# A change to a kernel

A Trainium2 kernel in Tile. Each change is traced through the code before it is run; then its result is given, and at the end why.

## The inputs

From the reference program:

~~~python
D_MODEL = 1024
BATCH = 1
SEQ = 256
DEPTH = 1
DEC_BATCH = 1
DEC_SEQ = 1024
PAST_LEN = 256
GRID_W = 64
MIX_WIDTH = D_MODEL
CONV_WIDTH = MIX_WIDTH // 2
SSD_WIDTH = MIX_WIDTH - CONV_WIDTH
SSD_HEAD_DIM = 64
SSD_HEADS = SSD_WIDTH // SSD_HEAD_DIM
SSD_GROUPS = 2
HEADS_PER_GROUP = SSD_HEADS // SSD_GROUPS
D_STATE = 128
CHUNK = 128
KSIZE = 3
D_FF = 2816
N_MOD = 6
EPS = 1e-6
SSD_CONV_CH = SSD_WIDTH + 2 * SSD_GROUPS * D_STATE
D_IN_PROJ = 3 * CONV_WIDTH + 2 * SSD_WIDTH + 2 * SSD_GROUPS * D_STATE + 2 * SSD_HEADS
kernel_name = "hybrid_shortconv_ssd_convffn_diffusion_step"
_drawn_inputs = setup_inputs
def setup_inputs(seed: int = 0) -> dict:
    key = jax.random.key(seed)
    ks = jax.random.split(key, 32)
    f32 = jnp.float32
    nrm = lambda k, shp, s: jax.random.normal(k, shp, f32) * s
    dt0 = jnp.exp(jax.random.uniform(ks[14], (DEPTH, 2, SSD_HEADS), f32, np.log(1e-3), np.log(1e-1)))
    return {
        "x_prompt": nrm(ks[0], (BATCH, SEQ, D_MODEL), 1.0),
        "x_sample": nrm(ks[1], (DEC_BATCH, DEC_SEQ, D_MODEL), 1.0),
        "state_ssd_fwd": nrm(ks[2], (DEC_BATCH, DEPTH, SSD_HEADS, SSD_HEAD_DIM, D_STATE), 0.5),
        "state_ssd_bwd": nrm(ks[3], (DEC_BATCH, DEPTH, SSD_HEADS, SSD_HEAD_DIM, D_STATE), 0.5),
        "c": nrm(ks[4], (DEC_BATCH, D_MODEL), 1.0),
        "c_ctx": nrm(ks[5], (D_MODEL,), 1.0),
        "g_norm1": 1.0 + nrm(ks[6], (DEPTH, D_MODEL), 0.02),
        "g_norm2": 1.0 + nrm(ks[7], (DEPTH, D_MODEL), 0.02),
        "w_ada": nrm(ks[8], (DEPTH, D_MODEL, N_MOD * D_MODEL), 0.5 * D_MODEL ** -0.5),
        "b_ada": nrm(ks[9], (DEPTH, N_MOD * D_MODEL), 0.02),
        "w_in": nrm(ks[10], (DEPTH, D_MODEL, D_IN_PROJ), D_MODEL ** -0.5),
        "w_conv_short": nrm(ks[11], (DEPTH, KSIZE, CONV_WIDTH), KSIZE ** -0.5),
        "w_conv_ssd": nrm(ks[12], (DEPTH, KSIZE, SSD_CONV_CH), KSIZE ** -0.5),
        "b_conv_ssd": nrm(ks[13], (DEPTH, SSD_CONV_CH), 0.02),
        "dt_bias": jnp.log(jnp.expm1(dt0)),
        "a_log": jnp.log(jax.random.uniform(ks[15], (DEPTH, 2, SSD_HEADS), f32, 1.0, 16.0)),
        "d_skip": 1.0 + nrm(ks[16], (DEPTH, SSD_HEADS), 0.1),
        "g_ssd_norm": 1.0 + nrm(ks[17], (DEPTH, SSD_WIDTH), 0.02),
        "w_out": nrm(ks[18], (DEPTH, MIX_WIDTH, D_MODEL), MIX_WIDTH ** -0.5),
        "w_up": nrm(ks[19], (DEPTH, D_MODEL, 2 * D_FF), D_MODEL ** -0.5),
        "w_ffn_conv": nrm(ks[20], (DEPTH, KSIZE, KSIZE, 2 * D_FF), KSIZE ** -1.0),
        "b_ffn_conv": nrm(ks[21], (DEPTH, 2 * D_FF), 0.02),
        "w_down": nrm(ks[22], (DEPTH, D_FF, D_MODEL), D_FF ** -0.5),
        "g_final": 1.0 + nrm(ks[23], (D_MODEL,), 0.02),
    }
def setup_inputs(seed=0):
    import zlib
    import numpy as np
    out = dict(_drawn_inputs(seed))
    spreads = {}
    factors = {'g_norm2': 8.0, 'd_skip': 3.871, 'g_ssd_norm': 8.0, 'b_ffn_conv': 8.0, 'g_final': 2.9}
    for name, (base, spread) in spreads.items():
        noise = np.random.default_rng([zlib.crc32(name.encode()), seed]).standard_normal(out[name].shape)
        drawn = base * np.exp(spread * noise) if base else spread * noise
        out[name] = __import__('jax').numpy.asarray(drawn.astype(out[name].dtype))
    for name, factor in factors.items():
        out[name] = (out[name] * factor).astype(out[name].dtype)
    return out
~~~

## The kernel

This version passes the check below.

~~~python
import numpy as np
import concourse.bass as bass
import concourse.tile as tile
from concourse import mybir
F32 = mybir.dt.float32
F32R = mybir.dt.float32r
AF = mybir.ActivationFunctionType
ALU = mybir.AluOpType
PSUM = bass.MemoryType.PSUM
DRAM = bass.MemoryType.DRAM
P = 128
D = 1024
KT = D // P
TP, TS = 256, 1024
TT = TP + TS
L = 128
NH = 8
HD = 64
N_IN = 24
N_FF = 22
GW = 64
EPS = 1e-6
TA = TP + 7 * GW
TB = TT - TA
OA = TP + 6 * GW
OB = TT - OA
GROUPS = [4, 4, 4, 4, 3, 3]
N_LOOP = 3
N_BOUND = 4
_SM = [("g1", 8), ("g2", 8), ("gf", 8), ("wcs", 12), ("wcx", 24), ("bcx", 8), ("dsk", 4),
       ("gsd", 4), ("wff", 44 * 9), ("bff", 44), ("bada", 48), ("cc", 16)]
def _sm_offsets():
    out, o = {}, 0
    for n, w in _SM:
        out[n] = (o, o + w)
        o += w
    return out, o
SMO, SMW = _sm_offsets()
class Norm:
    pass
def body(nc, tc, A):
    cnt = [0]
    def T(pool, shape, tag, bufs, dt=F32):
        cnt[0] += 1
        return pool.tile(list(shape), dt, tag=tag, bufs=bufs, name=f"{tag}_{cnt[0]}")
    def open_pool(name, side="left", **kw):
        g = tc.tile_pool(name=name, bufs=1, side=side, **kw)
        return g, g.__enter__()
    def close_pool(g):
        g.__exit__(None, None, None)
    act = nc.scalar.activation
    V = nc.vector
    dma = nc.sync.dma_start
    def tt(out, a, b, op, eng=None):
        (eng or V).tensor_tensor(out=out, in0=a, in1=b, op=op)
    def stt(out, a, s, b, op0, op1):
        V.scalar_tensor_tensor(out=out, in0=a, scalar=s, in1=b, op0=op0, op1=op1)
    def ts(out, a, s1, s2, op0, op1):
        V.tensor_scalar(out=out, in0=a, scalar1=s1, scalar2=s2, op0=op0, op1=op1)
    g_dr, dr = open_pool("dr", space=DRAM)
    g_con, con = open_pool("con")
    g_wst, wst = open_pool("wst")
    sm = T(con, [P, SMW], "sm", 1)
    wff0, wff1 = SMO["wff"]
    dma(sm[:, wff1:], A["sm"][:, wff1:])
    dma(sm[:, 0:wff0], A["sm"][:, 0:wff0])
    def smv(n):
        a, b = SMO[n]
        return sm[:, a:b]
    cst = T(con, [P, 128 + 40], "cst", 1)
    dma(cst, A["cst"][:, : 128 + 40])
    ident = cst[:, 0:128]
    sel = cst[:, 128:168]
    rows = T(con, [40, 2], "rows", 1)
    dma(rows, A["rows"])
    ones = T(con, [P, P], "ones", 1)
    V.memset(ones, 1.0)
    epsc = T(con, [P, 1], "epsc", 1)
    V.memset(epsc, EPS)
    arow = T(con, [40, 1], "arow", 1)
    act(arow, rows[:, 0:1], AF.Exp)
    ts(arow, arow, -1.0, None, ALU.mult, ALU.bypass)
    sc = T(con, [P, KT, 32], "sc", 1)
    V.memset(sc, 0.0)
    act(sc[:, :, 0:2], smv("cc").rearrange("p (k v) -> p k v", v=2), AF.Silu)
    mod = T(con, [P, 48, 2], "mod", 1)
    aff = T(con, [P, 2, KT, 2], "aff", 1)
    g_hs, hsp = open_pool("hsp", side="right")
    g_cv, cv = open_pool("cv", side="right")
    g_xy, xy = open_pool("xy", side="right")
    g_sd, sd = open_pool("sd")
    g_nrm, nrm = open_pool("nrm")
    g_ps, ps = open_pool("ps1", space=PSUM)
    def pacc():
        return T(ps, [P, 1024], "acc", 2)
    def pst():
        return T(ps, [P, 512], "yp", 1)
    def psa():
        return T(ps, [P, 512], "sa", 3)
    def wload(src, lo_eng, raw=None):
        if raw is None:
            raw = T(wst, [P, KT, P], "raw", 2)
        dma(raw, src)
        hi = T(wst, [P, KT, P], "whi", 3, F32R)
        act(hi, raw, AF.Copy)
        lo = T(wst, [P, KT, P], "wlo", 3, F32R)
        tt(lo, raw, hi.bitcast(F32), ALU.subtract, lo_eng)
        return hi, lo
    def mm3(outs, wh, wl, n):
        for k in range(n):
            for o, rh, rl in outs:
                nc.tensor.matmul(o, wh[:, k, :], rh(k), start=k == 0, stop=False)
            for o, rh, rl in outs:
                nc.tensor.matmul(o, wh[:, k, :], rl(k), start=False, stop=False)
            for o, rh, rl in outs:
                mm = nc.tensor.matmul(o, wl[:, k, :], rh(k), start=False, stop=k == n - 1)
        return mm
    def ada(cc, wt):
        pt = [psa(), psa()]
        for k in range(KT):
            w = wt()
            dma(w, A["w_ada"][k * P:(k + 1) * P, (cc - 2) * 1024:(cc - 1) * 1024])
            q = 32 * (k % 4)
            for i in range(2):
                nc.tensor.matmul(pt[i][q:q + 32, :], sc[:, k, :], w[:, i * 512:(i + 1) * 512],
                                 start=k < 4, stop=k >= 4, skip_group_check=True,
                                 tile_position=(0, q))
        for i in range(2):
            s = T(cv, [P, 1024], "cv", 4)
            act(s[:, 0:512], pt[i], AF.Copy)
            tp = psa()
            for b in range(4):
                nc.tensor.transpose(tp[:, b * P:(b + 1) * P], s[:, b * P:(b + 1) * P], ident)
            b0 = cc * 8 + i * 4
            V.tensor_reduce(out=mod[:, b0:b0 + 4, :],
                            in_=tp.rearrange("p (b g v) -> p b v g", b=4, g=4)[:, :, 0:2, :],
                            axis=mybir.AxisListType.X, op=ALU.add)
            tt(mod[:, b0:b0 + 4, :], mod[:, b0:b0 + 4, :],
               smv("bada")[:, b0:b0 + 4].unsqueeze(2).broadcast_to([P, 4, 2]), ALU.add)
    def make_aff(i, blk, g):
        stt(aff[:, i], mod[:, blk * 8:(blk + 1) * 8, :], 1.0,
            smv(g).unsqueeze(2).broadcast_to([P, KT, 2]), ALU.add, ALU.mult)
    def col(blk, k, v):
        return mod[:, blk * 8 + k, v:v + 1]
    def after(a, b):
        tc.add_manual_dep(a.ins, b.ins.name, mybir.DependencyInfo(
            mybir.DependencyClass.NoSync, mybir.DependencyReason.DATA), reason="table order")
    def lnexp_table(prev):
        t = nc.scalar.preload_act_table_set("natural_log_exp_and_others")
        after(t, prev)
        return t
    def rstd(out, acc_ap, n, psf, width, prev, behind=None):
        tab = lnexp_table(prev)
        for a in range(0, n, 512):
            b = min(n, a + 512)
            pp = psf()
            mm = nc.tensor.matmul(pp[:, 0:b - a], ones, acc_ap[:, a:b], start=True, stop=True)
            if behind is not None:
                after(mm, behind)
            ln = act(out[:, a:b], pp[:, 0:b - a], AF.Ln, scale=1.0 / width, bias=epsc)
            after(ln, tab)
        return act(out, out, AF.Exp, scale=-0.5)
    xT = A["xT"]
    xp = [T(cv, [P, 4, TP], "xl", 2) for _ in range(2)]
    for q in range(2):
        dma(xp[q], xT[:, 4 * q:4 * q + 4, 0:TP])
    accp = T(cv, [P, 4, TP], "cv", 4)
    sqp = T(cv, [P, 4, TP], "cv", 4)
    act(accp, xp[0], AF.Square)
    act(sqp, xp[1], AF.Square)
    tt(accp, accp, sqp, ALU.add)
    tt(accp[:, 0:2], accp[:, 0:2], accp[:, 2:4], ALU.add)
    pr_p = pst()
    for i in range(2):
        nc.tensor.matmul(pr_p[:, 0:TP], ones, accp[:, i], start=i == 0, stop=i == 1)
    xs = [T(nrm, [P, TS], "x", 8) for _ in range(KT)]
    pr_s = [psa(), psa()]
    for k in range(KT):
        dma(xs[k], xT[:, k, TP:TT])
        q = T(cv, [P, TS], "cv", 4)
        sq = act(q, xs[k], AF.Square)
        if k < 6 and k % 2 == 0:
            qe = q
            continue
        if k < 6:
            tt(q, q, qe, ALU.add)
        for i in range(2):
            nc.tensor.matmul(pr_s[i], ones, q[:, i * 512:(i + 1) * 512], start=k == 1, stop=k == KT - 1)
    tab = lnexp_table(sq)
    rp = T(cv, [P, TP], "cv", 4)
    rs = T(cv, [P, TS], "cv", 4)
    for r, a, b, src in ((rp, 0, TP, pr_p[:, 0:TP]), (rs, 0, 512, pr_s[0]), (rs, 512, TS, pr_s[1])):
        after(act(r[:, a:b], src, AF.Ln, scale=1.0 / D, bias=epsc), tab)
        act(r[:, a:b], r[:, a:b], AF.Exp, scale=-0.5)
    for q in range(2):
        tt(xp[q], xp[q], rp.unsqueeze(1).broadcast_to([P, 4, TP]), ALU.mult)
    wdt = T(sd, [P, KT, 32], "wdt", 1)
    dma(wdt, A["w_dt"])
    hp_hi = [T(sd, [P, 4, TP], "bc", 4, F32R) for _ in range(2)]
    hp_lo = [T(sd, [P, 4, TP], "bc", 4, F32R) for _ in range(2)]
    hs_hi, hs_lo = [], []
    modv = mod.rearrange("p (b k) v -> p b k v", k=KT)
    badav = smv("bada").rearrange("p (b k) -> p b k", k=KT)
    def ada_block(k):
        wa = [T(xy, [P, 4, 2 * P], "xs", 4) for _ in range(2)]
        for i in range(2):
            dma(wa[i], A["w_ad1"][k, i])
        pm = psa()
        for j in range(KT):
            q = 32 * (j % 4)
            nc.tensor.matmul(pm[q:q + 32, 0:2 * P], sc[:, j, :], wa[j // 4][:, j % 4, :],
                             start=j < 4, stop=j >= 4, skip_group_check=True, tile_position=(0, q))
        s = T(cv, [P, 2 * P], "cv", 4)
        act(s, pm[:, 0:2 * P], AF.Copy)
        tp = pst()
        for b in range(2):
            nc.tensor.transpose(tp[:, b * P:(b + 1) * P], s[:, b * P:(b + 1) * P], ident)
        V.tensor_reduce(out=modv[:, 0:2, k],
                        in_=tp[:, 0:2 * P].rearrange("p (b g v) -> p b v g", b=2, g=4)[:, :, 0:2, :],
                        axis=mybir.AxisListType.X, op=ALU.add)
        tt(modv[:, 0:2, k], modv[:, 0:2, k], badav[:, 0:2, k].unsqueeze(2).broadcast_to([P, 2, 2]),
           ALU.add)
        ts(aff[:, 0, k], modv[:, 1, k], 1.0, smv("g1")[:, k:k + 1], ALU.add, ALU.mult)
    pps = []
    ada_block(0)
    for k in range(KT):
        raw = T(wst, [P, N_LOOP, P], "raw", 2)
        dma(raw, A["w_l"][k])
        wh = T(wst, [P, N_LOOP, P], "whi", 3, F32R)
        act(wh, raw, AF.Copy)
        wl = T(wst, [P, N_LOOP, P], "wlo", 3, F32R)
        tt(wl, raw, wh.bitcast(F32), ALU.subtract, nc.gpsimd)
        if k < KT - 1:
            ada_block(k + 1)
        x = xs[k]
        tt(x, x, rs, ALU.mult)
        hi = T(hsp, [P, TS], "h", 16, F32R)
        act(hi, x, AF.Identity, scale=aff[:, 0, k, 1:2], bias=col(0, k, 1))
        ts(x, x, aff[:, 0, k, 1:2], col(0, k, 1), ALU.mult, ALU.add)
        lo = T(hsp, [P, TS], "h", 16, F32R)
        tt(lo, x, hi.bitcast(F32), ALU.subtract)
        hs_hi.append(hi)
        hs_lo.append(lo)
        if k == 0:
            pps = [[pp[:, 0:512], pp[:, 512:1024]] for pp in (pacc(), pacc())]
            pps.append([psa(), psa()])
            pps = pps[:N_LOOP]
        for t, pp in enumerate(pps):
            for n, (wt, ht) in enumerate(((wh, hi), (wh, lo), (wl, hi))):
                for i in range(2):
                    nc.tensor.matmul(pp[i], wt[:, t, :], ht[:, i * 512:(i + 1) * 512],
                                     start=k == 0 and n == 0, stop=k == KT - 1 and n == 2)
        q, i = k // 4, k % 4
        act(hp_hi[q][:, i], xp[q][:, i], AF.Identity, scale=aff[:, 0, k, 0:1], bias=col(0, k, 0))
        ts(xp[q][:, i], xp[q][:, i], aff[:, 0, k, 0:1], col(0, k, 0), ALU.mult, ALU.add)
        if i == 3:
            tt(hp_lo[q], xp[q], hp_hi[q].bitcast(F32), ALU.subtract, nc.gpsimd)
    def dtmm(h, n):
        pd = [psa() for _ in range(0, n, 512)]
        for k in range(KT):
            q = 32 * (k % 4)
            for a in range(0, n, 512):
                b = min(n, a + 512)
                nc.tensor.matmul(pd[a // 512][q:q + 32, 0:b - a], wdt[:, k, :], h(k)[:, a:b],
                                 start=k < 4, stop=k >= 4, skip_group_check=True,
                                 tile_position=(0, q))
        return pd
    class S:
        pass
    sets = []
    for name, t0, n, v in (("p", 0, TP, 0), ("s", TP, TS, 1)):
        s = S()
        s.name, s.t0, s.T, s.v, s.nc, s.n = name, t0, n, v, n // L, 0
        s.chunks = [(a, min(a + 512, n)) for a in range(0, n, 512)]
        s.csd = T(dr, [2, 2, 4, n], f"csd{name}", 1)
        s.sbd = T(dr, [s.nc, P, 512], f"sbd{name}", 1)
        sets.append(s)
    SP, SS = sets
    oad = T(dr, [4, 2, P, TT], "oad", 1)
    zd = T(dr, [4, P, TT], "zd", 1)
    last_mm = []
    def proj(s, m, lo_eng):
        s.n += 1
        wh, wl = wload(A["w_in"][m], lo_eng, T(nrm, [P, KT, P], "x", 8) if s.name == "p" else None)
        pp = pacc()
        outs = []
        for a, b in s.chunks:
            outs.append((pp[:, a:b], (lambda k, a=a, b=b: s.hi(k)[:, a:b]),
                         (lambda k, a=a, b=b: s.lo(k)[:, a:b])))
        last_mm.append(mm3(outs, wh, wl, KT))
        return pp[:, 0:s.T]
    def conv1d_sb(out, u, w, n):
        stt(out[:, 1:n], u[:, 0:n - 1], w[0], out[:, 1:n], ALU.mult, ALU.add)
        stt(out[:, 0:n - 1], u[:, 1:n], w[2], out[:, 0:n - 1], ALU.mult, ALU.add)
    def xbc(s, i, out, lo_eng):
        w = [smv("wcx")[:, i * 3 + t:i * 3 + t + 1] for t in range(3)]
        b = smv("bcx")[:, i:i + 1]
        if s.name == "s" and i < N_LOOP:
            u = pps[i]
            for c in range(2):
                act(out[:, c * 512:(c + 1) * 512], u[c], AF.Identity, scale=w[1], bias=b)
            stt(out[:, 1:513], u[0], w[0], out[:, 1:513], ALU.mult, ALU.add)
            stt(out[:, 513:TS], u[1][:, 0:511], w[0], out[:, 513:TS], ALU.mult, ALU.add)
            stt(out[:, 0:511], u[0][:, 1:512], w[2], out[:, 0:511], ALU.mult, ALU.add)
            stt(out[:, 511:TS - 1], u[1], w[2], out[:, 511:TS - 1], ALU.mult, ALU.add)
        else:
            pp = proj(s, 16 + i, lo_eng)
            act(out, pp, AF.Identity, scale=w[1], bias=b)
            conv1d_sb(out, pp, w, s.T)
        act(out, out, AF.Silu)
    def zproj(s, j, lo_eng):
        pp = proj(s, 12 + j, lo_eng)
        z = T(cv, [P, s.T], "xl", 2)
        act(z, pp, AF.Copy)
        dma(zd[j, :, s.t0:s.t0 + s.T], z)
    def outa(s, j, lo_eng):
        n = s.T
        w = [smv("wcs")[:, j * 3 + t:j * 3 + t + 1] for t in range(3)]
        p1 = proj(s, j, lo_eng)
        u = T(cv, [P, n], "cv", 4)
        act(u, p1, AF.Copy)
        p2 = proj(s, 8 + j, lo_eng)
        tt(u, p2, u, ALU.mult)
        v = T(cv, [P, n], "cv", 4)
        act(v, u, AF.Copy, scale=w[1])
        conv1d_sb(v, u, w, n)
        p3 = proj(s, 4 + j, lo_eng)
        tt(v, p3, v, ALU.mult)
        hi = T(cv, [P, n], "xl", 2, F32R)
        act(hi, v, AF.Copy)
        lo = T(cv, [P, n], "xl", 2, F32R)
        tt(lo, v, hi.bitcast(F32), ALU.subtract)
        dma(oad[j, 0, :, s.t0:s.t0 + n], hi.bitcast(F32))
        dma(oad[j, 1, :, s.t0:s.t0 + n], lo.bitcast(F32))
    def dtstage(s, pd):
        n = s.T
        d4 = T(cv, [P, n], "cv", 4)
        for a, b in s.chunks:
            act(d4[:, a:b], pd[a // 512][:, 0:b - a], AF.Copy)
        v = T(cv, [40, n], "cv", 4)
        for a, b in s.chunks:
            p2 = psa()
            nc.tensor.matmul(p2[0:40, 0:b - a], sel, d4[:, a:b], start=True, stop=True)
            vi = act(v[:, a:b], p2[0:40, 0:b - a], AF.Identity, bias=rows[:, 1:2])
        tab = lnexp_table(vi)
        u = T(cv, [40, n], "cv", 4)
        stt(u, v, -1.0, v, ALU.mult, ALU.min)
        after(act(u, u, AF.Exp), tab)
        w = T(cv, [40, n], "cv", 4)
        V.tensor_scalar(out=w, in0=u, scalar1=1.0, scalar2=None, op0=ALU.add)
        lw = T(cv, [40, n], "cv", 4)
        act(lw, w, AF.Ln)
        stt(u, w, -1.0, u, ALU.add, ALU.subtract)
        act(w, lw, AF.Exp, scale=-1.0)
        tt(u, u, w, ALU.mult)
        tt(lw, lw, u, ALU.subtract)
        stt(v, v, 0.0, lw, ALU.max, ALU.add)
        da = u
        V.tensor_scalar(out=da, in0=v, scalar1=arow, scalar2=None, op0=ALU.mult)
        rm = w
        rm3 = rm.rearrange("p (c l) -> p c l", l=L)
        V.memset(rm, 1.0)
        V.memset(rm3[0:32, :, 0:1], 0.0)
        V.memset(rm3[32:40, :, L - 1:L], 0.0)
        cs = lw
        V.tensor_tensor_scan(out=cs, data0=rm, data1=da, initial=0.0, op0=ALU.mult, op1=ALU.add)
        V.tensor_tensor_scan(out=cs[32:40, ::-1], data0=rm[32:40, ::-1], data1=da[32:40, ::-1],
                             initial=0.0, op0=ALU.mult, op1=ALU.add)
        dma(s.csd[:, 0], cs[0:8, :])
        dma(s.csd[:, 1], cs[32:40, :])
        V.tensor_scalar(out=v, in0=v, scalar1=1e-37, scalar2=None, op0=ALU.max)
        act(v, v, AF.Ln)
        tt(v, v, cs, ALU.subtract)
        ce = T(sd, [40, s.nc], f"ce{s.name}", 1)
        cs3 = cs.rearrange("p (c l) -> p c l", l=L)
        V.tensor_copy(ce[0:32, :], cs3[0:32, :, L - 1])
        V.tensor_copy(ce[32:40, :], cs3[32:40, :, 0])
        e2 = u
        tt(e2.rearrange("p (c l) -> p c l", l=L), v.rearrange("p (c l) -> p c l", l=L),
           ce.unsqueeze(2).broadcast_to([40, s.nc, L]), ALU.add)
        act(e2, e2, AF.Exp)
        s.tok = T(sd, [P, s.nc, 2, 40], f"tok{s.name}", 1)
        for c0 in range(0, s.nc, 4):
            cn = min(4, s.nc - c0)
            tp = psa()
            for c in range(cn):
                for i, src in enumerate((v, e2)):
                    o = (c * 2 + i) * 40
                    nc.tensor.transpose(tp[:, o:o + 40], src[:, (c0 + c) * L:(c0 + c + 1) * L],
                                        ident[0:40, 0:40])
            act(s.tok[:, c0:c0 + cn].rearrange("p c i r -> p (c i r)"), tp[:, 0:cn * 80], AF.Copy)
        dg = T(cv, [40, 8, 40], "cv", 4)
        for i in range(s.nc):
            V.tensor_scalar(out=dg[:, i, :], in0=ident[0:40, 0:40], scalar1=ce[:, i:i + 1],
                            scalar2=None, op0=ALU.mult)
        pdx = psa()
        nc.tensor.matmul(pdx[:, 0:s.nc * 40], ones[0:40, :],
                         dg[:, 0:s.nc].rearrange("p c r -> p (c r)"), start=True, stop=True)
        s.dec = T(sd, [P, s.nc, 40], f"dec{s.name}", 1)
        act(s.dec.rearrange("p c r -> p (c r)"), pdx[:, 0:s.nc * 40], AF.Exp)
    sw = [None]
    def tok_major(s, c, want_raw, r0):
        cl = slice(c * L, (c + 1) * L)
        xt = psa()
        for j in range(4):
            nc.tensor.transpose(xt[:, j * P:(j + 1) * P], s.X[j][:, cl], ident)
        bt = psa()
        for g in range(2):
            nc.tensor.transpose(bt[:, g * P:(g + 1) * P], s.B[g][:, cl], ident)
        btok = T(sw[0], [P, 2, P], "btok", 2)
        act(btok.rearrange("p g n -> p (g n)"), bt[:, 0:256], AF.Copy)
        xd = T(sw[0], [P, 512], "xd", 3)
        tt(xd.rearrange("p (h q) -> p h q", q=HD), xt.rearrange("p (h q) -> p h q", q=HD),
           s.tok[:, c, 1, r0:r0 + 8].unsqueeze(2).broadcast_to([P, NH, HD]), ALU.mult)
        xtok = None
        if want_raw:
            xtok = T(sw[0], [P, 512], "xd", 3)
            act(xtok, xt, AF.Copy)
        return btok, xd, xtok
    def state_step(s, c, st, btok, xd, r0, tag):
        ad = psa()
        for g in range(2):
            nc.tensor.matmul(ad[:, g * 256:(g + 1) * 256], btok[:, g, :],
                             xd[:, g * 256:(g + 1) * 256], start=True, stop=True)
        new = T(sw[0], [P, 512], tag, 3 if tag == "sb" else 2)
        if st is None:
            act(new, ad, AF.Copy)
        else:
            tt(new.rearrange("p (h q) -> p h q", q=HD), st.rearrange("p (h q) -> p h q", q=HD),
               s.dec[:, c, r0:r0 + 8].unsqueeze(2).broadcast_to([P, NH, HD]), ALU.mult)
            tt(new, ad, new, ALU.add)
        return new
    def ssd_pass1(s):
        if s.name == "s":
            st = T(sw[0], [P, 512], "sb", 3)
            dma(st, A["st"][:, 1])
        else:
            st = None
        for c in range(s.nc - 1, -1, -1):
            if st is not None:
                dma(s.sbd[c], st)
            if c == 0 and s.name == "s":
                break
            btok, xd, _ = tok_major(s, c, False, 32)
            st = state_step(s, c, st, btok, xd, 32, "sb")
        if s.name == "p":
            dma(A["o_stb"], st)
    def ssd_pass2(s):
        if s.name == "s":
            sf = T(sw[0], [P, 512], "sfw", 2)
            dma(sf, A["st"][:, 0])
        else:
            sf = None
        for c in range(s.nc):
            cl = slice(c * L, (c + 1) * L)
            has_b = not (s.name == "p" and c == s.nc - 1)
            if has_b:
                sb = T(sw[0], [P, 512], "sb", 3)
                dma(sb, s.sbd[c])
            btok, xd, xtok = tok_major(s, c, True, 0)
            gt = psa()
            for g in range(2):
                nc.tensor.matmul(gt[:, g * P:(g + 1) * P], s.B[g][:, cl], s.C[g][:, cl],
                                 start=True, stop=True)
            yp = T(ps, [P, 4, L], "yp", 1)
            for g in range(2):
                csb = T(sw[0], [P, 8, L], "csb", 2)
                dma(csb, s.csd[g].rearrange("a h l -> (a h) l")[:, cl].unsqueeze(0)
                    .broadcast_to([P, 8, L]))
                wm = T(sw[0], [P, 8, L], "wm", 2)
                tt(wm.rearrange("p (a h) l -> p a h l", a=2), csb.rearrange("p (a h) l -> p a h l", a=2),
                   s.mask.unsqueeze(2).broadcast_to([P, 2, 4, L]), ALU.add)
                for a in range(2):
                    for h in range(4):
                        r = 32 * a + 4 * g + h
                        act(wm[:, a * 4 + h, :], wm[:, a * 4 + h, :], AF.Exp,
                            bias=s.tok[:, c, 0, r:r + 1])
                act(csb, csb, AF.Exp)
                tt(wm[:, 0:4, :], wm[:, 0:4, :], wm[:, 4:8, :], ALU.add)
                tt(wm[:, 0:4, :], gt[:, g * P:(g + 1) * P].unsqueeze(1).broadcast_to([P, 4, L]),
                   wm[:, 0:4, :], ALU.mult)
                tt(csb, csb, s.C[g][:, cl].unsqueeze(1).broadcast_to([P, 8, L]), ALU.mult)
                for hh in range(4):
                    h = 4 * g + hh
                    o = yp[64 * (h % 2):64 * (h % 2) + 64, h // 2, :]
                    mms = [(xtok, wm[:, hh, :])]
                    if sf is not None:
                        mms.append((sf, csb[:, hh, :]))
                    if has_b:
                        mms.append((sb, csb[:, 4 + hh, :]))
                    for i, (lt, rr) in enumerate(mms):
                        nc.tensor.matmul(o, lt[:, h * HD:(h + 1) * HD], rr, start=i == 0,
                                         stop=i == len(mms) - 1, tile_position=(0, 64 * (h % 2)))
            for j in range(4):
                stt(s.X[j][:, cl], s.X[j][:, cl], smv("dsk")[:, j:j + 1], yp[:, j, :],
                    ALU.mult, ALU.add)
            if c < s.nc - 1 or s.name == "p":
                sf = state_step(s, c, sf, btok, xd, 0, "sfw")
        if s.name == "p":
            dma(A["o_stf"], sf)
    PV, PG = nc.vector, nc.gpsimd
    SP.hi = lambda k: hp_hi[k // 4][:, k % 4]
    SP.lo = lambda k: hp_lo[k // 4][:, k % 4]
    xall = T(xy, [P, 4, TP], "xp", 1)
    bcall = T(sd, [P, 4, TP], "bcp", 1)
    SP.X = [xall[:, i] for i in range(4)]
    bcp = [bcall[:, i] for i in range(4)]
    SP.B, SP.C = bcp[0:2], bcp[2:4]
    SS.hi = lambda k: hs_hi[k]
    SS.lo = lambda k: hs_lo[k]
    SS.X = [T(xy, [P, TS], "xs", 4) for _ in range(4)]
    for i in range(N_LOOP):
        xbc(SS, i, SS.X[i], PG)
    for i in range(8):
        xbc(SP, i, (SP.X + bcp)[i], PG if i % 3 else PV)
        if i == 1:
            pd_p = dtmm(lambda k: xp[k // 4][:, k % 4], TP)
        if i == 3:
            pd_s = dtmm(lambda k: xs[k], TS)
    dtstage(SP, pd_p)
    dtstage(SS, pd_s)
    for j in range(4):
        zproj(SP, j, PG if j % 2 else PV)
    for j in range(4):
        outa(SP, j, PG)
    bcs = [T(sd, [P, TS], "bc", 4) for _ in range(4)]
    SS.B, SS.C = bcs[0:2], bcs[2:4]
    for i in range(N_LOOP, 8):
        xbc(SS, i, (SS.X + bcs)[i], PV)
        if i >= 4:
            ada(i - 2, lambda: T(nrm, [P, 1024], "x", 8))
    make_aff(1, 4, "g2")
    close_pool(g_nrm)
    g_sw, sw[0] = open_pool("sw")
    mask = T(sw[0], [P, 2, L], "mask", 1)
    dma(mask, A["cst"][:, 168:168 + 256].rearrange("p (a l) -> p a l", a=2))
    SP.mask = SS.mask = mask
    ssd_pass1(SS)
    ssd_pass1(SP)
    ssd_pass2(SP)
    for j in range(4):
        zproj(SS, j, PG)
    ssd_pass2(SS)
    for j in range(4):
        outa(SS, j, PG)
    close_pool(g_sw)
    close_pool(g_sd)
    g_ya, ya = open_pool("ya")
    g_yb, yb = open_pool("yb")
    g_gt, gt_ = open_pool("gt")
    mya = [[T(ya, [P, TA], "ya", 8, F32R) for _ in range(2)] for _ in range(4)]
    myb = [[T(yb, [P, OB], "yb", 8, F32R) for _ in range(2)] for _ in range(4)]
    def gate(s, behind):
        n = s.T
        acc = T(gt_, [P, n], "gq", 3)
        for j in range(4):
            z = T(gt_, [P, n], "gz", 1)
            dma(z, zd[j, :, s.t0:s.t0 + n])
            act(z, z, AF.Silu)
            tt(s.X[j], s.X[j], z, ALU.mult)
            if j == 0:
                act(acc, s.X[j], AF.Square)
            else:
                q = T(gt_, [P, n], "gq", 3)
                sq = act(q, s.X[j], AF.Square)
                tt(acc, acc, q, ALU.add)
        r = T(gt_, [P, n], "gq", 3)
        rstd(r, acc, n, pst, 512, sq, behind)
        for j in range(4):
            y = s.X[j]
            stt(y, y, smv("gsd")[:, j:j + 1], r, ALU.mult, ALU.mult)
            parts = [(0, n, mya, s.t0)] if s.name == "p" else \
                [(0, TA - TP, mya, TP), (TA - TP, TS, myb, 0)]
            for a, b, dst, o in parts:
                hi = dst[j][0][:, o:o + b - a]
                act(hi, y[:, a:b], AF.Copy)
                tt(dst[j][1][:, o:o + b - a], y[:, a:b], hi.bitcast(F32), ALU.subtract)
    with tc.high_priority():
        gate(SP, last_mm[-5])
        gate(SS, last_mm[-3])
    close_pool(g_xy)
    close_pool(g_gt)
    close_pool(g_cv)
    close_pool(g_hs)
    close_pool(g_ps)
    g_ps, ps = open_pool("ps2", space=PSUM)
    g_oa, oa = open_pool("oa")
    g_x1, x1p = open_pool("x1")
    g_nt, nt = open_pool("nt")
    g_ob, ob = open_pool("ob", side="right")
    moa = [[T(oa, [P, TA], "oa", 8, F32R) for _ in range(2)] for _ in range(4)]
    for j in range(4):
        for i in range(2):
            dma(moa[j][i].bitcast(F32), oad[j, i, :, 0:TA])
    x1 = [T(x1p, [P, TT], "x1", 8) for _ in range(KT)]
    for k in range(KT):
        dma(x1[k], xT[:, k, :])
    mob = [[T(ob, [P, TB], "ob", 8, F32R) for _ in range(2)] for _ in range(4)]
    for j in range(4):
        for i in range(2):
            dma(mob[j][i].bitcast(F32), oad[j, i, :, TA:TT])
    def pacc2():
        return T(ps, [P, 1024], "acc", 3)
    def pdn():
        return T(ps, [P, 512], "dn", 2)
    mixa = mya + moa
    mixb = myb + mob
    PARTS_A = [(0, 0, TP, 0), (512, TP, TA, 1)]
    PARTS_B = [(256, 0, 256, 1), (512, 256, TB, 1)]
    def wout(src, parts, t0):
        for m in range(KT):
            wh, wl = wload(A["w_out"][m], PV)
            pp = pacc2()
            outs = []
            for c, a, b, v in parts:
                outs.append((pp[:, c:c + b - a],
                             (lambda k, a=a, b=b: src[k][0][:, a:b]),
                             (lambda k, a=a, b=b: src[k][1][:, a:b])))
            mm3(outs, wh, wl, KT)
            for c, a, b, v in parts:
                xx = x1[m][:, t0 + a:t0 + b]
                stt(xx, pp[:, c:c + b - a], col(2, m, v), xx, ALU.mult, ALU.add)
    def stat_steps(t0, n, st):
        def step(k):
            x = x1[k][:, t0:t0 + n]
            if k == 0:
                st.acc = T(nt, [P, TA], "nacc", 1)[:, 0:n]
                act(st.acc, x, AF.Square)
            else:
                q = T(nt, [P, TA], "nq", 2)[:, 0:n]
                st.sq = act(q, x, AF.Square)
                tt(st.acc, st.acc, q, ALU.add)
        def fin():
            st.r = T(nt, [P, TA], "nr", 1)[:, 0:n]
            rstd(st.r, st.acc, n, pdn, D, st.sq)
        return [lambda k=k: step(k) for k in range(KT)] + [fin]
    def norm2_steps(t0, n, parts, alloc, done):
        st = Norm()
        def step(k):
            t = T(nt, [P, TA], "nq", 2)[:, 0:n]
            tt(t, x1[k][:, t0:t0 + n], st.r, ALU.mult)
            hi, lo = alloc(k, 0), alloc(k, 1)
            for c, a, b, v in parts:
                act(hi[:, a:b], t[:, a:b], AF.Identity, scale=aff[:, 1, k, v:v + 1], bias=col(3, k, v))
                ts(t[:, a:b], t[:, a:b], aff[:, 1, k, v:v + 1], col(3, k, v), ALU.mult, ALU.add)
            tt(lo, t, hi.bitcast(F32), ALU.subtract)
            done(k, hi, lo)
        return stat_steps(t0, n, st) + [lambda k=k: step(k) for k in range(KT)]
    wout(mixa, PARTS_A, 0)
    h2 = {}
    def alloc_a(k, i):
        return T(ya, [P, TA], "ya", 8, F32R) if k < 4 else T(oa, [P, TA], "oa", 8, F32R)
    for f in norm2_steps(0, TA, PARTS_A, alloc_a, lambda k, hi, lo: h2.__setitem__(k, (hi, lo))):
        f()
    wout(mixb, PARTS_B, TA)
    close_pool(g_ob)
    dma(sm[:, wff0:wff1], A["sm"][:, wff0:wff1])
    g_ff, ff = open_pool("ff")
    h2d = T(dr, [KT, 2, P, TB], "h2d", 1)
    ptd = T(dr, [2 * N_FF, P, 2 * GW], "ptd", 1)
    def norm2_b_steps():
        def alloc(k, i):
            return T(nt, [P, TB], "nh", 2, F32R)
        def done(k, hi, lo):
            dma(h2d[k, 0], hi.bitcast(F32))
            dma(h2d[k, 1], lo.bitcast(F32))
        return norm2_steps(TA, TB, [(0, 0, TB, 1)], alloc, done)
    def up(blk, m, h2s):
        wh, wl = wload(A["w_up"][m], PG)
        pp = pacc2()
        parts = PARTS_A if blk == 0 else PARTS_B
        outs = []
        for c, a, b, v in parts:
            outs.append((pp[:, c:c + b - a], (lambda k, a=a, b=b: h2s[k][0][:, a:b]),
                         (lambda k, a=a, b=b: h2s[k][1][:, a:b])))
        mm3(outs, wh, wl, KT)
        w = [smv("wff")[:, m * 9 + t:m * 9 + t + 1] for t in range(9)]
        bias = smv("bff")[:, m:m + 1]
        cc = T(ff, [P, 768], "cc", 4)
        def tap(o, u, t):
            stt(o, u, w[t], o, ALU.mult, ALU.add)
        if blk == 0:
            up_, op_ = pp[:, 0:TP], cc[:, 0:TP]
            act(op_, up_, AF.Identity, scale=w[4], bias=bias)
            u = pp[:, 512:960].rearrange("p (r c) -> p r c", c=GW)
            o = cc[:, TP:768].rearrange("p (r c) -> p r c", c=GW)
            act(o[:, 0:7], u, AF.Identity, scale=w[4], bias=bias)
            act(o[:, 7], u[:, 6], AF.Identity, scale=w[1], bias=bias)
            tap(o[:, 1:7], u[:, 0:6], 1)
            tap(o[:, 1:8, 1:], u[:, 0:7, :GW - 1], 0)
            tap(o[:, 1:8, :GW - 1], u[:, 0:7, 1:], 2)
            tap(o[:, 0:7, 1:], u[:, :, :GW - 1], 3)
            tap(o[:, 0:7, :GW - 1], u[:, :, 1:], 5)
            tap(o[:, 0:6, 1:], u[:, 1:7, :GW - 1], 6)
            tap(o[:, 0:6], u[:, 1:7], 7)
            tap(o[:, 0:6, :GW - 1], u[:, 1:7, 1:], 8)
            tap(op_[:, 1:], up_[:, :TP - 1], 3)
            tap(op_[:, :TP - 1], up_[:, 1:], 5)
            dma(ptd[m], cc[:, OA:768])
        else:
            u = pp[:, 256:832].rearrange("p (r c) -> p r c", c=GW)
            o = cc[:, 0:OB].rearrange("p (r c) -> p r c", c=GW)
            dma(cc[:, 0:2 * GW], ptd[m])
            act(o[:, 2:10], u[:, 1:9], AF.Identity, scale=w[4], bias=bias)
            tap(o[:, 1], u[:, 0], 4)
            tap(o[:, 2:10, 1:], u[:, 0:8, :GW - 1], 0)
            tap(o[:, 2:10], u[:, 0:8], 1)
            tap(o[:, 2:10, :GW - 1], u[:, 0:8, 1:], 2)
            tap(o[:, 1:10, 1:], u[:, :, :GW - 1], 3)
            tap(o[:, 1:10, :GW - 1], u[:, :, 1:], 5)
            tap(o[:, 0:9, 1:], u[:, :, :GW - 1], 6)
            tap(o[:, 0:9], u, 7)
            tap(o[:, 0:9, :GW - 1], u[:, :, 1:], 8)
        return cc
    NO = OA
    assert OA == OB == 640
    def up_pair(blk, gi, j, h2s, between):
        cg = up(blk, j, h2s)
        between()
        cu = up(blk, N_FF + j, h2s)
        g = cg[:, 0:NO]
        act(g, g, AF.Silu)
        tt(g, g, cu[:, 0:NO], ALU.mult, PG if blk == 1 and gi == 0 else PV)
        if gi % 2 == 0:
            hi, lo = [T(yb, [P, NO], "yb", 8, F32R) for _ in range(2)]
        else:
            hi, lo = [T(ff, [P, NO], "g2", 8, F32R) for _ in range(2)]
        act(hi, g, AF.Copy)
        tt(lo, g, hi.bitcast(F32), ALU.subtract, PG)
        return hi, lo
    DPARTS = [[(0, TP, 0), (TP, NO, 1)], [(0, 320, 1), (320, NO, 1)]]
    def down(blk, gi, gs, ms):
        nj = GROUPS[gi]
        j0 = sum(GROUPS[:gi])
        t0 = 0 if blk == 0 else OA
        for m in ms:
            raw = T(ff, [P, 4, P], "draw", 2)[:, 0:nj]
            off = (j0 * KT + m * nj) * P * P
            dma(raw, A["w_down"][off:off + nj * P * P].rearrange("(p j c) -> p j c", p=P, j=nj))
            wh = T(ff, [P, 4, P], "dhi", 2, F32R)[:, 0:nj]
            act(wh, raw, AF.Copy)
            wl = T(ff, [P, 4, P], "dlo", 2, F32R)[:, 0:nj]
            tt(wl, raw, wh.bitcast(F32), ALU.subtract, PG)
            for a, b, v in DPARTS[blk]:
                o = pdn()[:, 0:b - a]
                mm3([(o, (lambda k: gs[k][0][:, a:b]), (lambda k: gs[k][1][:, a:b]))], wh, wl, nj)
                xx = x1[m][:, t0 + a:t0 + b]
                stt(xx, o, col(5, m, v), xx, ALU.mult, ALU.add)
    def final_steps(t0, n):
        st = Norm()
        def step(k):
            t = T(nt, [P, TA], "nq", 2)[:, 0:n]
            stt(t, x1[k][:, t0:t0 + n], smv("gf")[:, k:k + 1], st.r, ALU.mult, ALU.mult)
            dma(A["o_y"][k, :, t0:t0 + n], t)
        return stat_steps(t0, n, st) + [lambda k=k: step(k) for k in range(KT)]
    def down_last(gi, gs):
        nj = GROUPS[gi]
        j0 = sum(GROUPS[:gi])
        assert 2 * nj <= KT
        ws = []
        for m in range(0, KT, 2):
            raw = T(wst, [P, KT, P], "raw", 2)
            for i in range(2):
                off = (j0 * KT + (m + i) * nj) * P * P
                dma(raw[:, i * nj:(i + 1) * nj],
                    A["w_down"][off:off + nj * P * P].rearrange("(p j c) -> p j c", p=P, j=nj))
            if m < 6:
                wh = T(wst, [P, KT, P], "whi", 3, F32R)
                wl = T(wst, [P, KT, P], "wlo", 3, F32R)
                act(wh[:, 0:2 * nj], raw[:, 0:2 * nj], AF.Copy)
                tt(wl[:, 0:2 * nj], raw[:, 0:2 * nj], wh[:, 0:2 * nj].bitcast(F32), ALU.subtract, PG)
                ws += [(wh[:, i * nj:(i + 1) * nj], wl[:, i * nj:(i + 1) * nj]) for i in range(2)]
            else:
                for i in range(2):
                    r = raw[:, i * nj:(i + 1) * nj]
                    wh = T(ya, [P, nj, P], "ya", 8, F32R)
                    act(wh, r, AF.Copy)
                    wl = T(oa, [P, nj, P], "oa", 8, F32R)
                    tt(wl, r, wh.bitcast(F32), ALU.subtract, PG)
                    ws.append((wh, wl))
        for a, b in ((0, 384), (384, NO)):
            last = b == NO
            t0, n = OA + a, b - a
            qs, us = [], {}
            for m in range(KT):
                pp = pacc2()[:, 0:n]
                mm3([(pp, (lambda k: gs[k][0][:, a:b]), (lambda k: gs[k][1][:, a:b]))], *ws[m], nj)
                xx = x1[m][:, t0:t0 + n]
                stt(xx, pp, col(5, m, 1), xx, ALU.mult, ALU.add)
                q = T(oa, [P, TA], "oa", 8)[:, 0:n]
                sq = act(q, xx, AF.Square)
                if not last or m in (2, 6):
                    us[m] = T(ya, [P, TA], "ya", 8)[:, 0:n] if last else T(yb, [P, NO], "yb", 8)[:, 0:n]
                    act(us[m], xx, AF.Copy, scale=smv("gf")[:, m:m + 1])
                if m == 0 or m >= 6:
                    qs.append(q)
                else:
                    tt(qs[0], qs[0], q, ALU.add)
            tab = None if last else lnexp_table(sq)
            pr = pdn()[:, 0:n]
            for i, q in enumerate(qs):
                nc.tensor.matmul(pr, ones, q, start=i == 0, stop=i == len(qs) - 1)
            r = T(nt, [P, TA], "nr", 1)[:, 0:n]
            ln = act(r, pr, AF.Ln, scale=1.0 / D, bias=epsc)
            if tab is not None:
                after(ln, tab)
            act(r, r, AF.Exp, scale=-0.5)
            for k in range(KT):
                if k in us:
                    t = us[k]
                    tt(t, t, r, ALU.mult, PG)
                else:
                    t = T(yb, [P, NO], "yb", 8)[:, 0:n]
                    stt(t, x1[k][:, t0:t0 + n], smv("gf")[:, k:k + 1], r, ALU.mult, ALU.mult)
                (nc.scalar if last and k % 2 else nc.sync).dma_start(A["o_y"][k, :, t0:t0 + n], t)
    prev = None
    for blk in range(2):
        steps = norm2_b_steps() if blk == 0 else final_steps(0, OA)
        if blk == 0:
            hh = [h2[k] for k in range(KT)]
        else:
            hh = []
            for k in range(KT):
                pr = [T(ya, [P, TA], "ya", 8, F32R) if k < 4 else T(oa, [P, TA], "oa", 8, F32R)
                      for _ in range(2)]
                for i in range(2):
                    dma(pr[i][:, 0:TB].bitcast(F32), h2d[k, i])
                hh.append(pr)
        for gi, nj in enumerate(GROUPS):
            cur, j0 = [], sum(GROUPS[:gi])
            late = 4 if blk == 1 and gi == len(GROUPS) - 1 else 1
            left = list(range(0 if gi else N_BOUND, KT))
            def some(slot):
                if prev is not None:
                    todo = KT if gi else KT - N_BOUND
                    n = -((late - todo) * max(slot - 1, 0) // (2 * nj - 1))
                    if slot == 2 * nj:
                        n = todo
                    ms = [left.pop(0) for _ in range(n - (todo - len(left)))]
                    down(*((blk, gi - 1) if gi else (0, len(GROUPS) - 1)), prev, ms)
            for i in range(nj):
                cur.append(up_pair(blk, gi, j0 + i, hh, lambda: some(2 * i + 1)))
                some(2 * i + 2)
                if gi >= 1 and steps:
                    steps.pop(0)()
            prev = cur
        assert not steps
        if blk == 0:
            down(blk, len(GROUPS) - 1, prev, range(N_BOUND))
        else:
            down_last(len(GROUPS) - 1, prev)
    for g in (g_ff, g_nt, g_x1, g_oa, g_yb, g_ya, g_wst, g_con, g_ps, g_dr):
        close_pool(g)
_OUT = [("o_y", (KT, P, TT)), ("o_stf", (P, 512)), ("o_stb", (P, 512))]
def _layout(inp):
    a = {k: np.ascontiguousarray(np.asarray(v)) for k, v in inp.items()}
    f = np.float32
    def chan(v):
        return v.reshape(-1, P).T
    x = np.concatenate([a["x_prompt"][0], a["x_sample"][0]], axis=0)
    out = {"xT": x.T.reshape(KT, P, TT).transpose(1, 0, 2)}
    w_in = a["w_in"][0]
    out["w_in"] = w_in[:, :N_IN * P].reshape(KT, P, N_IN, P).transpose(2, 1, 0, 3)
    w_dt = np.zeros((P, KT, 32), f)
    w_dt[:, :, 0:16] = w_in[:, N_IN * P:].reshape(KT, P, 16).transpose(1, 0, 2)
    out["w_dt"] = w_dt
    w_ada = a["w_ada"][0]
    out["w_ad1"] = w_ada[:, :2 * D].reshape(2, 4, P, 2, KT, P).transpose(4, 0, 2, 1, 3, 5)
    out["w_ada"] = w_ada[:, 2 * D:]
    out["w_l"] = w_in[:, 16 * P:(16 + N_LOOP) * P].reshape(KT, P, N_LOOP, P)
    out["w_out"] = np.roll(a["w_out"][0].reshape(KT, P, KT, P), -4, axis=0).transpose(2, 1, 0, 3)
    out["w_up"] = a["w_up"][0].reshape(KT, P, 2 * N_FF, P).transpose(2, 1, 0, 3)
    wd = a["w_down"][0].reshape(N_FF, P, KT, P)
    blocks, j0 = [], 0
    for nj in GROUPS:
        blocks.append(wd[j0:j0 + nj].transpose(2, 1, 0, 3).reshape(-1))
        j0 += nj
    out["w_down"] = np.concatenate(blocks)
    sm = {
        "g1": chan(a["g_norm1"][0]), "g2": chan(a["g_norm2"][0]), "gf": chan(a["g_final"]),
        "wcs": a["w_conv_short"][0].reshape(3, 4, P).transpose(2, 1, 0).reshape(P, 12),
        "wcx": a["w_conv_ssd"][0].reshape(3, 8, P).transpose(2, 1, 0).reshape(P, 24),
        "bcx": chan(a["b_conv_ssd"][0]),
        "dsk": chan(np.repeat(a["d_skip"][0], HD)),
        "gsd": chan(a["g_ssd_norm"][0]),
        "wff": a["w_ffn_conv"][0].reshape(9, 2 * N_FF, P).transpose(2, 1, 0).reshape(P, -1),
        "bff": chan(a["b_ffn_conv"][0]), "bada": chan(a["b_ada"][0]),
        "cc": np.stack([chan(a["c_ctx"]), chan(a["c"][0])], axis=2).reshape(P, 16),
    }
    out["sm"] = np.concatenate([sm[n] for n, _ in _SM], axis=1)
    rows = np.zeros((40, 2), f)
    for i, n in enumerate(("a_log", "dt_bias")):
        rows[0:8, i] = a[n][0, 0]
        rows[32:40, i] = a[n][0, 1]
    out["rows"] = rows
    out["st"] = np.stack([a[n][0, 0].transpose(2, 0, 1).reshape(P, 512)
                          for n in ("state_ssd_fwd", "state_ssd_bwd")], axis=1)
    cst = np.zeros((P, 128 + 40 + 256), f)
    cst[:, 0:128] = np.eye(P, dtype=f)
    for r in range(P):
        i = r % 32
        if i < 8:
            cst[r, 128 + i] = 1.0
        elif i < 16:
            cst[r, 128 + 32 + i - 8] = 1.0
    l_, s_ = np.arange(L)[None, :], np.arange(L)[:, None]
    cst[:, 168:296] = np.where(l_ >= s_, 0.0, -1e30)
    cst[:, 296:424] = np.where(l_ <= s_, 0.0, -1e30)
    out["cst"] = cst
    return {k: np.ascontiguousarray(v) for k, v in out.items()}
def kernel(**inputs):
    import concourse.bacc as _bacc
    from concourse.bass_utils import run_bass_kernel_spmd as _run
    nc = _bacc.Bacc("TRN2", target_bir_lowering=False, num_devices=1)
    lay = _layout(inputs)
    arrays, A = {}, {}
    for n, v in lay.items():
        arrays[f"in_{n}"] = v
        A[n] = nc.dram_tensor(f"in_{n}", v.shape, mybir.dt.from_np(v.dtype), kind="ExternalInput").ap()
    for n, shape in _OUT:
        A[n] = nc.dram_tensor(f"out_{n}", shape, F32, kind="ExternalOutput").ap()
    with tile.TileContext(nc) as tc:
        body(nc, tc, A)
    r = _run(nc, [arrays], core_ids=[0]).results[0]
    y = np.ascontiguousarray(r["out_o_y"].reshape(D, TT).T)
    def state(v):
        return np.ascontiguousarray(v.reshape(P, NH, HD).transpose(1, 2, 0))[None, None]
    return (y[None, :TP], y[None, TP:], state(r["out_o_stf"]), state(r["out_o_stb"]))
~~~

## The check

Each version is built for the chip and then run in the instruction-level simulator with its race detector on. The run must end, and the outputs must be finite and agree with the reference within bounds. A version can fail by a data race, a semaphore race, a deadlock, NaN or inf, wrong values, a read of memory that it has not written, or a refusal by the build. The simulator fills memory that was never written with NaN and refuses most reads of bytes that still belong to an earlier tile. Tile gives a tile its slot at its first write; tiles of one tag take their slots in the order in which the code first writes them, while other ready work may be reordered; a deadlock over slots is found when the kernel is built. The race detector takes semaphore waits and drains, with what follows from them, as order. Queue order serves between TensorE's matmuls and transposes, except in the row-tile case below; on another engine it does not order a compute instruction's write after an earlier compute instruction's read, whatever the distance. It also counts as data races, when nothing orders them, two engines on one PSUM bank and 32-partition quadrant, reads included; two matmuls from different row tiles of one tiling mode into one bank and quadrant; and two Pool instructions in which different Q7 cores both read or both write the same 16 partitions, the cores being counted from each operand's start partition. A wait on an engine's compute instruction covers its earlier compute instructions. Most reads of SBUF or PSUM bytes last written under another tensor's name are refused, padding included.

## Change 1, to the kernel above

~~~diff
--- before.py
+++ after.py
@@ -25,7 +25,7 @@
 OA = TP + 6 * GW
 OB = TT - OA
 GROUPS = [4, 4, 4, 4, 3, 3]
-N_LOOP = 3
+N_LOOP = 2
 N_BOUND = 4
 _SM = [("g1", 8), ("g2", 8), ("gf", 8), ("wcs", 12), ("wcx", 24), ("bcx", 8), ("dsk", 4),
        ("gsd", 4), ("wff", 44 * 9), ("bff", 44), ("bada", 48), ("cc", 16)]
@@ -221,7 +221,16 @@
         tt(modv[:, 0:2, k], modv[:, 0:2, k], badav[:, 0:2, k].unsqueeze(2).broadcast_to([P, 2, 2]),
            ALU.add)
         ts(aff[:, 0, k], modv[:, 1, k], 1.0, smv("g1")[:, k:k + 1], ALU.add, ALU.mult)
+    def dtmm(pd, ks, h, n):
+        for k in ks:
+            q = 32 * (k % 4)
+            for a in range(0, n, 512):
+                b = min(n, a + 512)
+                nc.tensor.matmul(pd[a // 512][q:q + 32, 0:b - a], wdt[:, k, :], h(k)[:, a:b],
+                                 start=k < 4, stop=k >= 4, skip_group_check=True,
+                                 tile_position=(0, q))
     pps = []
+    pd_s = [psa(), psa()]
     ada_block(0)
     for k in range(KT):
         raw = T(wst, [P, N_LOOP, P], "raw", 2)
@@ -243,8 +252,6 @@
         hs_lo.append(lo)
         if k == 0:
             pps = [[pp[:, 0:512], pp[:, 512:1024]] for pp in (pacc(), pacc())]
-            pps.append([psa(), psa()])
-            pps = pps[:N_LOOP]
         for t, pp in enumerate(pps):
             for n, (wt, ht) in enumerate(((wh, hi), (wh, lo), (wl, hi))):
                 for i in range(2):
@@ -254,17 +261,8 @@
         act(hp_hi[q][:, i], xp[q][:, i], AF.Identity, scale=aff[:, 0, k, 0:1], bias=col(0, k, 0))
         ts(xp[q][:, i], xp[q][:, i], aff[:, 0, k, 0:1], col(0, k, 0), ALU.mult, ALU.add)
         if i == 3:
+            dtmm(pd_s, range(k - 3, k + 1), lambda k: xs[k], TS)
             tt(hp_lo[q], xp[q], hp_hi[q].bitcast(F32), ALU.subtract, nc.gpsimd)
-    def dtmm(h, n):
-        pd = [psa() for _ in range(0, n, 512)]
-        for k in range(KT):
-            q = 32 * (k % 4)
-            for a in range(0, n, 512):
-                b = min(n, a + 512)
-                nc.tensor.matmul(pd[a // 512][q:q + 32, 0:b - a], wdt[:, k, :], h(k)[:, a:b],
-                                 start=k < 4, stop=k >= 4, skip_group_check=True,
-                                 tile_position=(0, q))
-        return pd
     class S:
         pass
     sets = []
@@ -307,12 +305,12 @@
             pp = proj(s, 16 + i, lo_eng)
             act(out, pp, AF.Identity, scale=w[1], bias=b)
             conv1d_sb(out, pp, w, s.T)
-        act(out, out, AF.Silu)
+        return act(out, out, AF.Silu)
     def zproj(s, j, lo_eng):
         pp = proj(s, 12 + j, lo_eng)
         z = T(cv, [P, s.T], "xl", 2)
         act(z, pp, AF.Copy)
-        dma(zd[j, :, s.t0:s.t0 + s.T], z)
+        nc.scalar.dma_start(zd[j, :, s.t0:s.t0 + s.T], z)
     def outa(s, j, lo_eng):
         n = s.T
         w = [smv("wcs")[:, j * 3 + t:j * 3 + t + 1] for t in range(3)]
@@ -332,17 +330,20 @@
         tt(lo, v, hi.bitcast(F32), ALU.subtract)
         dma(oad[j, 0, :, s.t0:s.t0 + n], hi.bitcast(F32))
         dma(oad[j, 1, :, s.t0:s.t0 + n], lo.bitcast(F32))
-    def dtstage(s, pd):
-        n = s.T
-        d4 = T(cv, [P, n], "cv", 4)
+    def dtcopy(s, pd):
+        d4 = T(wst, [P, s.T], "raw", 2) if s.name == "s" else T(cv, [P, s.T], "cv", 4)
         for a, b in s.chunks:
             act(d4[:, a:b], pd[a // 512][:, 0:b - a], AF.Copy)
+        return d4
+    def dtstage(s, d4, behind):
+        n = s.T
         v = T(cv, [40, n], "cv", 4)
         for a, b in s.chunks:
             p2 = psa()
             nc.tensor.matmul(p2[0:40, 0:b - a], sel, d4[:, a:b], start=True, stop=True)
             vi = act(v[:, a:b], p2[0:40, 0:b - a], AF.Identity, bias=rows[:, 1:2])
         tab = lnexp_table(vi)
+        after(tab, behind)
         u = T(cv, [40, n], "cv", 4)
         stt(u, v, -1.0, v, ALU.mult, ALU.min)
         after(act(u, u, AF.Exp), tab)
@@ -509,18 +510,20 @@
     SS.hi = lambda k: hs_hi[k]
     SS.lo = lambda k: hs_lo[k]
     SS.X = [T(xy, [P, TS], "xs", 4) for _ in range(4)]
+    d4_s = dtcopy(SS, pd_s)
     for i in range(N_LOOP):
         xbc(SS, i, SS.X[i], PG)
     for i in range(8):
-        xbc(SP, i, (SP.X + bcp)[i], PG if i % 3 else PV)
+        silu = xbc(SP, i, (SP.X + bcp)[i], PG if i % 3 else PV)
         if i == 1:
-            pd_p = dtmm(lambda k: xp[k // 4][:, k % 4], TP)
-        if i == 3:
-            pd_s = dtmm(lambda k: xs[k], TS)
-    dtstage(SP, pd_p)
-    dtstage(SS, pd_s)
+            pd_p = [psa()]
+            dtmm(pd_p, range(KT), lambda k: xp[k // 4][:, k % 4], TP)
+            d4_p = dtcopy(SP, pd_p)
     for j in range(4):
         zproj(SP, j, PG if j % 2 else PV)
+        if j == 0:
+            dtstage(SP, d4_p, silu)
+    dtstage(SS, d4_s, silu)
     for j in range(4):
         outa(SP, j, PG)
     bcs = [T(sd, [P, TS], "bc", 4) for _ in range(4)]
~~~

### Trace

1. Hunks in order.
 - `N_LOOP` 3→2: width of `in_w_l`, the loop's raw/whi/wlo tiles, the split of `xbc(SS, i)`.
 - `dtmm` moves above the loop and takes `pd` and `ks`. `pd_s = [psa(), psa()]` is made there (tag `sa`, 3 banks).
 - The third `pps` pair is dropped.
 - `dtmm(pd_s, ...)` runs at `i == 3`, so at k=3 and k=7.
 - `xbc` returns its Silu instruction. `zproj` stores through `nc.scalar.dma_start`.
 - `dtstage` splits into `dtcopy` (`raw` in `wst` for s, `cv` for p) and a stage with `after(tab, behind)`.
 - The call order changes: `dtcopy(SS)` early, `dtcopy(SP)` at i=1, `dtstage(SP)` after z block 0, `dtstage(SS)` after z block 3.

2. Shapes with `N_LOOP = 2`. `w_in[:, 2048:2304].reshape(8, 128, 2, 128)` holds 1024×256 elements, which fits. `raw` is [128,2,128] and `A["w_l"][k]` is the same. `pps` has two entries from two `pacc()` tiles, so t is 0 and 1 and `wt[:, t, :]` is in range. The tag sizes stay at 1024 floats because `wload` still makes `[P, KT, P]`.

3. Is X block 2 still produced for the sample? The final loop is `range(N_LOOP, 8)`, i=2..7. At i=2 the test `i < N_LOOP` is false, so `proj(s, 18, PV)` reads `A["w_in"][18]` (24 blocks exist) and writes all 1024 columns of `SS.X[2]` by Identity, two conv taps and Silu. The `ada` calls stay at i=4..7, giving cc=2..5. First readers of `SS.X[2]` are in `tok_major`, later. `last_mm[-5]` and `[-3]` count from the end, where the twelve `outa(SS)` projections are unchanged.

4. PSUM slots. `acc` 2×2 banks, `yp` 1, `sa` 3: eight banks, as before. `pd_s` is created before `ada_block(0)`, but its first write is at k=3. First writes of `sa` therefore go: `pr_s` pair, `pm` for ada blocks 0 to 4, `pd_s[0]`, `pd_s[1]`, `pm` 5, 6, 7. From k=3 `pd_s` holds two banks and one is left. `pm` 5 needs one bank and is freed by `act(s, pm...)`. Could k=7 starve? `xs[7]` needs `aff` from `ada_block(7)`, whose `pm` takes the third bank while its transpose uses `pst()`. No other `sa` tile lives then, because the third `pps` pair is gone. No cycle; with that pair kept there would be one.

5. Accumulation in `pd_s`. k=0..3 write quadrants 0, 32, 64, 96 with `start=True`; k=4..7 add to the same quadrants with `start=False`. The Trainium skill's PSUM page says `first_mm` clears bank × written quadrants only. k=1 clears quadrant 1, not quadrant 0. Between k=3 and k=7 the other matmuls (`pps`, `pm`, transposes) go to other tiles, hence other banks. So the bits of `pd_s` survive from k=3 to k=7. All use K=128, `tile_position=(0, q)`, one row tile, so the row-tile rule is not touched. `wdt` has 32 columns, so each quadrant is fully written before the 128-partition copy.

6. Which value of `xs[k]` is read? At trip 3, `xs[0..3]` have had `tt(x, x, rs)` and `ts(x, x, aff..., col...)`, the modulated h. The old call read that same content. Trip 7 reads `xs[4..7]`, all after their `ts`. `wdt` is loaded before the loop. The inner `k` of `dtmm` is local, so `range(k - 3, k + 1)` does not disturb the loop.

7. `x` slots. SP projection raws reuse `x`; they need `xs[0]` released, whose last readers are `lo` and the k=3 `dtmm`. These readers now precede the raws in code, which removes a dependence on reordering.

8. `raw` slots. Order of first writes: w_l raws 0..7, `d4_s`, then the raw of `xbc(SS, 2)`. `d4_s` takes one of two slots until the `sel` matmuls in `dtstage(SS)`. SP projections pass `T(nrm, ..., "x", 8)`, so none of them asks for `raw`. The second raw of the final loop waits for `d4_s`, and `dtstage(SS)` needs nothing from that loop. Both chunks 0:512 and 512:1024 of `d4_s` are written before reading.

9. `cv` slots. `d4_p` is first written after the loop's copies; `rs` is dead after trip 7. Stage SP: `d4_p`, `v`, `u`, `w` fill four; `lw` waits for `d4_p`, read last by the `sel` matmul, which precedes it. `dg` waits for `w`, dead after `act(w, lw, ...)`, its use as `rm`, and the scans. Stage SS has only `v, u, w, lw` and then `dg` in `w`'s slot. `zproj` between them uses `xl`, whose two slots are `xp`; their readers (`dtmm(pd_p)`, the `hp_lo` subtraction) come earlier. Closed.

10. `pd_p = [psa()]` serves the one chunk (0,256), `pd[0][q:q+32, 0:256]`. All of it is written by k=0..7, then copied by `dtcopy`. At that point `pd_s` has been copied out too, so `sa` has room.

11. Does `after(tab, behind)` close a cycle? `after(a, b)` puts a behind b, as in `after(ln, tab)`. `silu` ends as the i=7 Silu of the prompt. It depends on projection 23, an `acc` pair, whi/wlo and an `x` slot, none of which waits for `dtstage`. Both instructions are on ScalarE and `silu` is earlier in code. Other Silu and Copy activations between `tab` and the Ln are a cost question: the skill's ScalarE page says the back end loads a table before every activation that needs one.

12. ACT-issued z stores. `z` is written by ACT and sent by a DMA from the ACT queue. Could the DMA read early? Tile tracks the RAW on `z` and emits the wait; the same holds for z's slot reuse and for the Sync loads of `zd` in `gate`. Plain copies are legal on ACT's HWDGE, and `down_last` already issues some there. Stored ranges j × (0..256, 256..1280) are disjoint.

13. The riskiest access is the `pd_s` group left open from k=3 to k=7 with two of three `sa` banks held. It is closed by `pps` holding only `pacc()` tiles and by `start=k < 4` acting per quadrant. No step found a missing order, unwritten byte or slot cycle, so the forecast is that the version passes.

Verdict before the run: it passes the check (chance of passing: 88 in 100).

### Result

The version passed the check.

## Why change 1 passed

A near version deadlocked:

~~~text
DeadlockException: Deadlock detected!
Tile raw_291_1698 (needed by I-1699, InstDMACopy from kernel.py::103) is waiting for a slot of tag 'raw' of pool 'wst' (bufs=2); all of that tag's slots are held by raw_283_1580, raw_287_1639.
Tile cv_180_939 (needed by I-940, InstActivation from kernel.py::353) is waiting for a slot of tag 'cv' of pool 'cv' (bufs=4); all of that tag's slots are held by cv_136_587, cv_176_929, cv_178_934, cv_179_937.
Tile acc_228_1223 (needed by I-1224, InstMatmult from kernel.py::112) is waiting for a slot of tag 'acc' of pool 'ps1' (bufs=2); all of that tag's slots are held by acc_218_1154, acc_223_1187.
[cut]
~~~

From that version to this one:

~~~diff
--- before.py
+++ after.py
@@ -332,5 +332,5 @@
         dma(oad[j, 1, :, s.t0:s.t0 + n], lo.bitcast(F32))
     def dtcopy(s, pd):
-        d4 = T(cv, [P, s.T], "cv", 4)
+        d4 = T(wst, [P, s.T], "raw", 2) if s.name == "s" else T(cv, [P, s.T], "cv", 4)
         for a, b in s.chunks:
             act(d4[:, a:b], pd[a // 512][:, 0:b - a], AF.Copy)
~~~

The tight place is the four slots of tag `cv` during `dtstage(SP, d4_p, silu)`. `d4_s` is written early by `dtcopy(SS, pd_s)` and read only by the `sel` matmuls of `dtstage(SS, d4_s, silu)`, whose `p2` tiles come after every `sa` tile of the prompt stage. `T(wst, [P, s.T], "raw", 2)` keeps it out of `cv`. The prompt stage then holds `d4_p`, `v`, `u`, `w`, and `lw` takes the slot that `d4_p` leaves after its `sel` matmul.

The near version put `d4_s` into `cv`. Once `d4_p` was gone, `d4_s`, `v`, `u` and `w` filled the tag. The message lists four holders, and `cv_180_939` waits at an activation. The name counter fits: `cv_176_929` is `v`, 177 is `p2`, then `u`, `w`, and 180 is `lw`, written by `act(lw, w, AF.Ln)`. Counting the `T` calls from the start gives 136 for the tile of `dtcopy(SS, pd_s)`, so `cv_136_587` is `d4_s`. Its release needs the sample stage's `sel` matmuls. They write `p2` tiles of tag `sa`, which in that tag's order follow the prompt stage's `tp` and `pdx`, and the data of `tp` depends on `lw`. The `raw` and `acc` waits likely follow from this one.

In `raw` the long life is harmless, because the prompt projections pass `T(nrm, [P, KT, P], "x", 8)` and the other slot stays usable. The rule is the stated one: slots are given at first write, in code order within a tag.

On a chip. No chip run of this version is shown, and a pass in the simulator leaves that open.

The trace in hindsight. The forecast was right. Step 9 decided it, with step 8: four tiles fill `cv` and `lw` waits only for `d4_p`, because `d4_s` sits in `raw`. Step 13 ranked the open `pd_s` group as riskiest; the near run shows the `cv` count was the tighter one.

In step 8, the first raw of the final loop takes the other slot and frees it after its `act` and `tt`.

The pass settles that the slots and the `after(tab, behind)` edge make no cycle in the build. Step 4's remark that the kept third pair would deadlock is not run.

To carry over. When a copy is moved ahead of another stage that draws on the same tag, add its tile to that stage's peak of live tiles and see whether its last reader lies behind a first write of that tag.
